# A change to a kernel

A Trainium2 kernel in raw Bass for eight cores. Each change is traced through the code before it is run; then its result is given, and at the end why.

## The reference

~~~python
import jax, jax.numpy as jnp
from jax import lax
import numpy as np
D_MODEL = 1024
BATCH = 8
SEQ = 4096
DEPTH = 1
MLSTM_HEADS = 4
MLSTM_DIM = D_MODEL
MLSTM_HEAD_DIM = MLSTM_DIM // MLSTM_HEADS
MLSTM_CHUNK = 64
CONV_WIDTH = 3
SGU_DIM = D_MODEL
SGU_GROUPS = 8
SGU_GROUP_DIM = SGU_DIM // SGU_GROUPS
SGU_CHUNK = 128
FF_DIM = 4 * D_MODEL
N_BRANCH = 2
N_GATE_ROWS = 4
F_BIAS_LO = 3.0
F_BIAS_HI = 6.0
EPS = 1e-6
IN_SIZES = (2 * MLSTM_DIM, MLSTM_DIM, MLSTM_DIM, SGU_DIM, SGU_DIM, N_BRANCH * D_MODEL, N_GATE_ROWS * MLSTM_HEADS)
D_IN = 2 * MLSTM_DIM + MLSTM_DIM + MLSTM_DIM + SGU_DIM + SGU_DIM + N_BRANCH * D_MODEL + N_GATE_ROWS * MLSTM_HEADS
kernel_name = 'hybrid_mlstm_sgu_block'
def rmsnorm(x, g):
    xf = x.astype(jnp.float32)
    y = xf * lax.rsqrt(jnp.mean(xf * xf, axis=-1, keepdims=True) + EPS)
    return (y * g.astype(jnp.float32)).astype(x.dtype)
def layernorm(x, g, b):
    xf = x.astype(jnp.float32)
    mu = jnp.mean(xf, axis=-1, keepdims=True)
    var = jnp.mean(jnp.square(xf - mu), axis=-1, keepdims=True)
    y = (xf - mu) * lax.rsqrt(var + EPS) * g.astype(jnp.float32) + b.astype(jnp.float32)
    return y.astype(x.dtype)
def modulate(h, shift, scale):
    return h * (1 + scale[:, None, :]) + shift[:, None, :]
def centred_conv(x, w, b):
    pad = CONV_WIDTH // 2
    S = x.shape[1]
    xp = jnp.pad(x, ((0, 0), (pad, pad), (0, 0)))
    y = b
    for j in range(CONV_WIDTH):
        y = y + xp[:, j:j + S, :] * w[j]
    return y
def mlstm_scan(q, k, v, li, lf):
    B, H, S, dk = q.shape
    dv = v.shape[-1]
    L = MLSTM_CHUNK
    NC = S // L
    def chunks(a):
        return jnp.moveaxis(a.reshape((B, H, NC, L) + a.shape[3:]), 2, 0)
    mask = jnp.tril(jnp.ones((L, L), dtype=bool))
    def step(carry, xs):
        C, n, m = carry
        qc, kc, vc, lic, lfc = xs
        b = jnp.cumsum(lfc, axis=-1)
        bL = b[..., -1]
        Dm = b[..., :, None] - b[..., None, :] + lic[..., None, :]
        Dm = jnp.where(mask, Dm, -jnp.inf)
        inter = b + m[..., None]
        m_t = jnp.maximum(inter, jnp.max(Dm, axis=-1))
        w_inter = jnp.exp(inter - m_t)
        P = jnp.exp(Dm - m_t[..., None]) * jnp.einsum('bhtd,bhsd->bhts', qc, kc)
        num = w_inter[..., None] * jnp.einsum('bhtd,bhde->bhte', qc, C) + jnp.einsum('bhts,bhse->bhte', P, vc)
        den = w_inter * jnp.einsum('bhtd,bhd->bht', qc, n) + jnp.sum(P, axis=-1)
        h = num / jnp.maximum(jnp.abs(den), jnp.exp(-m_t))[..., None]
        g = bL[..., None] - b + lic
        m_new = jnp.maximum(bL + m, jnp.max(g, axis=-1))
        wk = jnp.exp(g - m_new[..., None])[..., None] * kc
        decay = jnp.exp(bL + m - m_new)
        C_new = decay[..., None, None] * C + jnp.einsum('bhsd,bhse->bhde', wk, vc)
        n_new = decay[..., None] * n + jnp.sum(wk, axis=-2)
        return (C_new, n_new, m_new), h
    init = (jnp.zeros((B, H, dk, dv), jnp.float32),
            jnp.zeros((B, H, dk), jnp.float32),
            jnp.zeros((B, H), jnp.float32))
    _, hs = lax.scan(step, init, (chunks(q), chunks(k), chunks(v), chunks(li), chunks(lf)))
    return jnp.moveaxis(hs, 0, 2).reshape(B, H, S, dv)
def mlstm_bidirectional(q, k, v, gates):
    fwd = mlstm_scan(q, k, v, gates[0], jax.nn.log_sigmoid(gates[1]))
    flip = lambda a: jnp.flip(a, axis=2)
    bwd = mlstm_scan(flip(q), flip(k), flip(v), flip(gates[2]), flip(jax.nn.log_sigmoid(gates[3])))
    return fwd + flip(bwd)
def spatial_gating(u, v, ln_g, ln_b, w_s, b_s):
    B, S, _ = v.shape
    NC = S // SGU_CHUNK
    vn = layernorm(v, ln_g, ln_b).reshape(B, NC, SGU_CHUNK, SGU_GROUPS, SGU_GROUP_DIM)
    s = jnp.einsum('gpq,bnqgc->bnpgc', w_s, vn) + b_s.T[None, None, :, :, None]
    return u * s.reshape(B, S, SGU_DIM)
def hybrid_layer(x, mod, norm1_g, norm2_g, w_in, b_if, conv_w, conv_b, mh_g,
                 ln_v_g, ln_v_b, w_s, b_s, w_out, w1, w2):
    B, S, _ = x.shape
    H, dh = MLSTM_HEADS, MLSTM_HEAD_DIM
    sh1, sc1, g1, sh2, sc2, g2 = jnp.split(mod, 6, axis=-1)
    h = modulate(rmsnorm(x, norm1_g), sh1, sc1)
    z = h @ w_in
    cuts = []
    acc = 0
    for sz in IN_SIZES[:-1]:
        acc += sz
        cuts.append(acc)
    qk, v_a, o_a, u_b, v_b, mg_pre, if_pre = jnp.split(z, cuts, axis=-1)
    qk = jax.nn.silu(centred_conv(qk, conv_w, conv_b))
    q_a, k_a = jnp.split(qk, 2, axis=-1)
    def heads(a):
        return a.reshape(B, S, H, dh).transpose(0, 2, 1, 3).astype(jnp.float32)
    qh = heads(q_a) * (dh ** -0.5)
    kh = heads(k_a)
    vh = heads(v_a)
    gates = (if_pre.reshape(B, S, N_GATE_ROWS, H) + b_if).transpose(2, 0, 3, 1).astype(jnp.float32)
    hA = mlstm_bidirectional(qh, kh, vh, gates)
    hA = hA * lax.rsqrt(jnp.mean(hA * hA, axis=-1, keepdims=True) + EPS)
    hA = hA.transpose(0, 2, 1, 3).reshape(B, S, MLSTM_DIM) * mh_g.astype(jnp.float32)
    y_a = hA.astype(x.dtype) * jax.nn.sigmoid(o_a)
    y_b = spatial_gating(jax.nn.gelu(u_b, approximate=False), jax.nn.gelu(v_b, approximate=False),
                         ln_v_g, ln_v_b, w_s, b_s)
    gate_a, gate_b = jnp.split(jax.nn.sigmoid(mg_pre), 2, axis=-1)
    mix = gate_a * y_a + gate_b * y_b
    x = x + g1[:, None, :] * (mix @ w_out)
    h2 = modulate(rmsnorm(x, norm2_g), sh2, sc2)
    x = x + g2[:, None, :] * (jnp.square(jax.nn.relu(h2 @ w1)) @ w2)
    return x
def setup_inputs(seed: int = 0) -> dict:
    key = jax.random.key(seed)
    ks = jax.random.split(key, 20)
    D = D_MODEL
    H = MLSTM_HEADS
    nrm = jax.random.normal
    f32 = jnp.float32
    x = nrm(ks[0], (BATCH, SEQ, D), f32)
    c = nrm(ks[1], (BATCH, D), f32)
    w_ada = nrm(ks[2], (DEPTH, D, 6 * D), f32) * (0.5 * D ** -0.5)
    b_ada = 0.01 * nrm(ks[3], (DEPTH, 6 * D), f32)
    norm1_g = 1.0 + 0.01 * nrm(ks[4], (DEPTH, D), f32)
    norm2_g = 1.0 + 0.01 * nrm(ks[5], (DEPTH, D), f32)
    w_in = nrm(ks[6], (DEPTH, D, D_IN), f32) * D ** -0.5
    f_lin = jnp.linspace(F_BIAS_LO, F_BIAS_HI, H, dtype=f32)
    zeros_h = jnp.zeros((H,), f32)
    b_if = jnp.stack([zeros_h, f_lin, zeros_h, f_lin])[None] + 0.1 * nrm(ks[7], (DEPTH, N_GATE_ROWS, H), f32)
    conv_w = nrm(ks[8], (DEPTH, CONV_WIDTH, 2 * MLSTM_DIM), f32) * CONV_WIDTH ** -0.5
    conv_b = 0.01 * nrm(ks[9], (DEPTH, 2 * MLSTM_DIM), f32)
    mh_g = 1.0 + 0.01 * nrm(ks[10], (DEPTH, MLSTM_DIM), f32)
    ln_v_g = 1.0 + 0.01 * nrm(ks[11], (DEPTH, SGU_DIM), f32)
    ln_v_b = 0.01 * nrm(ks[12], (DEPTH, SGU_DIM), f32)
    w_s = nrm(ks[13], (DEPTH, SGU_GROUPS, SGU_CHUNK, SGU_CHUNK), f32) * SGU_CHUNK ** -0.5
    b_s = 1.0 + 0.1 * nrm(ks[14], (DEPTH, SGU_GROUPS, SGU_CHUNK), f32)
    w_out = nrm(ks[15], (DEPTH, D, D), f32) * D ** -0.5
    w1 = nrm(ks[16], (DEPTH, D, FF_DIM), f32) * D ** -0.5
    w2 = nrm(ks[17], (DEPTH, FF_DIM, D), f32) * FF_DIM ** -0.5
    normf_g = 1.0 + 0.01 * nrm(ks[18], (D,), f32)
    return {'x': x, 'c': c, 'w_ada': w_ada, 'b_ada': b_ada, 'norm1_g': norm1_g, 'norm2_g': norm2_g,
            'w_in': w_in, 'b_if': b_if, 'conv_w': conv_w, 'conv_b': conv_b, 'mh_g': mh_g,
            'ln_v_g': ln_v_g, 'ln_v_b': ln_v_b, 'w_s': w_s, 'b_s': b_s, 'w_out': w_out,
            'w1': w1, 'w2': w2, 'normf_g': normf_g}
def reference(x, c, w_ada, b_ada, norm1_g, norm2_g, w_in, b_if, conv_w, conv_b, mh_g,
              ln_v_g, ln_v_b, w_s, b_s, w_out, w1, w2, normf_g):
    c_act = jax.nn.silu(c)
    for l in range(DEPTH):
        mod = c_act @ w_ada[l] + b_ada[l]
        x = hybrid_layer(x, mod, norm1_g[l], norm2_g[l], w_in[l], b_if[l], conv_w[l], conv_b[l],
                         mh_g[l], ln_v_g[l], ln_v_b[l], w_s[l], b_s[l], w_out[l], w1[l], w2[l])
    return rmsnorm(x, normf_g)
~~~

## The kernel

This version passes the check below. Parts that the changes do not touch are left out, as marked.

~~~python
import numpy as np
import ml_dtypes
from contextlib import ExitStack
import concourse.bass as bass
import concourse.mybir as mybir
from concourse.bass_utils import run_bass_kernel_spmd
F32 = mybir.dt.float32
BF16 = mybir.dt.bfloat16
ALU = mybir.AluOpType
AF = mybir.ActivationFunctionType
D = 1024
S = 4096
NT = 32
DIN = 8208
# ... lines 15 to 29 left out
class Op:
    __slots__ = ("eng", "fn", "deps", "gid", "seg", "signal", "dsem", "dval", "count", "occ", "lat",
                 "pos", "fin", "nrem", "succ", "rdy", "waits", "is_bar", "line", "soft", "_excl", "rank")
SYNC_LAT = 0.35
class Sched:
# ... lines 35 to 40 left out
        self.consts = []
    def R(self, *key):
        r = self.res.get(key)
        if r is None:
            r = Res(key)
            self.res[key] = r
        return r
    def op(self, eng, fn, reads=(), writes=(), dsem=None, occ=0.3, lat=None):
# ... lines 49 to 55 left out
        o.dsem = dsem
        o.dval = 0
        o.count = 0
        o.occ = occ
        o.lat = occ if lat is None else lat
# ... lines 61 to 69 left out
        def add(d, is_soft=False):
# ... lines 71 to 74 left out
        if excl:
            reads = [r for r in reads if r.name[0] != "bank"]
        if any(r.name[0] == "consts" for r in reads):
            reads = list(reads) + self.consts
# ... lines 79 to 91 left out
        writes = list(writes) + excl
        if dsem is not None:
            add(dsem.last, is_soft=True)
            dsem.n += 1
            o.dval = 16 * dsem.n
            dsem.last = o
# ... lines 98 to 108 left out
    def alias(self, old, new):
        prev = []
        for key in old:
            r = self.R(*key)
            prev += ([r.lw] if r.lw is not None else []) + r.rd
        prev = list({o.gid: o for o in prev}.values())
        for key in new:
            r = self.R(*key)
            assert r.lw is None and not r.rd, key
            r.rd = list(prev)
    def barrier(self):
        self.seg += 1
    def schedule(self):
# ... lines 122 to 127 left out
        for si, ops in enumerate(segs):
# ... lines 129 to 132 left out
            for o in ops:
                for d in o.deps:
                    d.succ.append(o)
            urgent = si in self.by_rank
            ready = {e: [] for e in ENGS}
            pend = {e: [] for e in ENGS}
            for o in ops:
                if o.nrem == 0:
                    heapq.heappush(pend[o.eng], (0.0, o.gid, o))
            free = {e: 0.0 for e in ENGS}
            seg_order = {e: [] for e in ENGS}
            left = len(ops)
            while left:
                best = None
                for e in ENGS:
                    if ready[e]:
                        st = free[e]
                    elif pend[e]:
                        st = max(pend[e][0][0], free[e])
                    else:
                        continue
                    if best is None or st < best[0]:
                        best = (st, e)
                st, e = best
                while pend[e] and pend[e][0][0] <= st + 1e-9:
                    rt, gid, o = heapq.heappop(pend[e])
                    heapq.heappush(ready[e], ((o.rank, gid, o) if urgent else (rt, gid, o)))
                o = heapq.heappop(ready[e])[2]
                free[e] = st + o.occ
                o.fin = st + o.lat
                seg_order[e].append(o)
                left -= 1
                for sc in o.succ:
                    lat = 0.0 if (sc.eng == o.eng and o.dsem is None) else SYNC_LAT
                    sc.rdy = max(sc.rdy, o.fin + lat)
                    sc.nrem -= 1
                    if sc.nrem == 0:
                        heapq.heappush(pend[sc.eng], (sc.rdy, sc.gid, sc))
            last_dma = {}
            for o in ops:
                if o.dsem is not None:
                    last_dma[o.dsem] = o
            bar = Op()
            bar.eng = "sp"; bar.fn = None; bar.gid = -1; bar.seg = si; bar.signal = False
            bar.dsem = None; bar.dval = 0; bar.count = 0; bar.is_bar = True
            bar.deps = [seg_order[e][-1] for e in ENGS if e != "sp" and seg_order[e]] + list(last_dma.values())
            seg_order["sp"].append(bar)
            if si + 1 < nseg:
                for e in ENGS:
                    if e != "sp":
                        b2 = Op()
                        b2.eng = e; b2.fn = None; b2.gid = -1; b2.seg = si; b2.signal = False
                        b2.dsem = None; b2.dval = 0; b2.count = 0; b2.is_bar = True
# ... lines 186 to 192 left out
        for e in ENGS:
            seen = {}
            for o in order[e]:
                need = {}
                for d in o.deps:
                    if d.gid in getattr(o, "soft", ()):
                        continue
                    if d.dsem is not None:
                        key, val = d.dsem, d.dval
# ... lines 202 to 210 left out
                for key, (val, d) in need.items():
                    seen[key] = val
                    if d.dsem is None:
                        d.signal = True
                    o.waits.append(d)
        for e in ENGS:
            c = 0
            for o in order[e]:
                if o.signal and o.dsem is None:
# ... lines 220 to 222 left out
def build_program(debug=False, stop_after=99):
    nc = bass.Bass("TRN2", target_bir_lowering=False)
    SCH = Sched()
    R = SCH.R
    def din(name, shape, dt=F32):
        return nc.dram_tensor(name, list(shape), dt, kind="ExternalInput").ap()
    x = din("x", [S, D])
    c_b = din("c_b", [128, 8])
    w_ada = din("w_ada", [D, 6 * D])
    b_ada = din("b_ada", [1, 6 * D])
    n1gb = din("n1gb", [128, D])
    n2gp = din("n2gp", [128, 8])
    w_in = din("w_in", [D, DIN])
    bifb = din("bifb", [128, 512])
    cwp = din("cwp", [128, 48])
    cbp = din("cbp", [128, 16])
    mhgb = din("mhgb", [128, D])
    lngb = din("lngb", [128, D])
    lnbb = din("lnbb", [128, D])
    wsT = din("wsT", [128, 1024])
    bsp = din("bsp", [128, 8])
# ... lines 244 to 247 left out
    cmask = din("cmask", [128, 640])
    identb = din("identb", [128, 128], BF16)
    out = nc.dram_tensor("out", [S, D], F32, kind="ExternalOutput").ap()
    sk = "ExternalOutput" if debug else "Internal"
    mod_d = nc.dram_tensor("mod_d", [6 * D], F32, kind=sk).ap()
    mix_d = nc.dram_tensor("mix_d", [S, D], BF16, kind=sk).ap()
    hf_d = [nc.dram_tensor(f"hf{j}_d", [S, 256], F32, kind=sk).ap() for j in range(2)]
    wq_d = [nc.dram_tensor(f"wq{j}_d", [128, 8, 768], BF16, kind=sk).ap() for j in range(4)]
    wg_d = [nc.dram_tensor(f"wg{j}_d", [128, 8, 512], BF16, kind=sk).ap() for j in range(4)]
# ... lines 257 to 261 left out
    with es:
        arena = es.enter_context(nc.sbuf_tensor("arena", [128, ARENA_WORDS], F32))
        ps_all = es.enter_context(nc.psum_tensor("ps", [128, 4096], F32))[:, :]
        banks = [ps_all[:, i * 512:(i + 1) * 512] for i in range(8)]
        esem = {e: es.enter_context(nc.semaphore(f"sem_{e}")) for e in ENGS}
        nsem = [0]
        def new_dsem():
            nsem[0] += 1
            return DSem(es.enter_context(nc.semaphore(f"dsem{nsem[0]}")))
        ptr = [0]
        def alloc(shape, dt=F32):
            n = 1
            for s_ in shape[1:]:
                n *= s_
            nb = n * (4 if dt == F32 else 2)
            nb = (nb + 31) // 32 * 32
            off = ptr[0]
            ptr[0] += nb
            assert (ptr[0] <= top[0] or off >= top[0]) and ptr[0] <= ARENA_WORDS * 4, ("arena overflow", ptr[0], top[0])
            ap = arena[:, off // 4:(off + nb) // 4]
            if dt != F32:
                ap = ap.bitcast(dt)
            ap = ap[:, 0:n]
            if len(shape) == 3:
                ap = ap.rearrange("p (a b) -> p a b", a=shape[1], b=shape[2])
            return ap
# ... lines 288 to 299 left out
        def bank_bf(i):
            return banks[i][:, :].bitcast(BF16)
        def PB(i):
            return R("bank", i)
# ... lines 304 to 307 left out
            return n
        def E(eng, fn, reads=(), writes=(), occ=0.3):
            return SCH.op(eng, fn, reads, writes, occ=occ)
        def DMA(q, o_ap, i_ap, reads, writes, sem, **kw):
            if q == "pool":
                sem = new_dsem()
            nbytes = nfree(o_ap) * o_ap.shape[0] * (4 if o_ap.dtype == F32 else 2)
            return SCH.op(q, lambda e, o_ap=o_ap, i_ap=i_ap, kw=kw: e.dma_start(out=o_ap, in_=i_ap, **kw),
                          reads, writes, dsem=sem, occ=0.4 if q == "sp" else 1.5, lat=3.0 + nbytes / (200e3 if q == 'sp' else 120e3))
        def MMG(items, reads, writes, share=1):
            def fn(e, items=items):
                ins = None
                for (o_, l_, r_, st, sp) in items:
                    ins = e.matmul(o_, l_, r_, start=st, stop=sp)
                return ins
            t = 0.0
            for (o_, l_, r_, st, sp) in items:
                t += max(64, nfree(r_)) * 0.000417 * (4 if l_.dtype == F32 else 1) + 0.0025
            t /= share
            return SCH.op("pe", fn, reads, writes, occ=t, lat=t + 0.15)
# ... lines 328 to 335 left out
        def ACTF(o_, i_, func, reads, writes, eng="act", **kw):
            t = 0.17 + nfree(o_) * 0.000833 + (0.19 if "accum_out" in kw else 0.0)
            t += 0.093 * sum(not isinstance(kw.get(n_, 1.0), float) for n_ in ("scale", "bias"))
            return SCH.op("act", lambda e, o_=o_, i_=i_, func=func, kw=kw: e.activation(o_, i_, func, **kw),
                          reads, writes, occ=t)
# ... lines 341 to 349 left out
        def TT(eng, o_, a_, b_, op, reads, writes):
            return E(eng, lambda e, o_=o_, a_=a_, b_=b_, op=op: e.tensor_tensor(o_, a_, b_, op), reads, writes,
                     0.6 if op == ALU.pow else vcost(eng, o_))
        def STT(o_, a_, sc, b_, op0, op1, reads, writes):
            return E("dve", lambda e, o_=o_, a_=a_, sc=sc, b_=b_, op0=op0, op1=op1:
                     e.scalar_tensor_tensor(o_, a_, sc, b_, op0, op1), reads, writes, vcost("dve", o_))
        def RSTD(ve_ap, out_ap, r_in, r_out):
            return TT("pool", out_ap, ve_ap, neghalf[:, 0:1], ALU.pow, [r_in, RC], [r_out])
        RC = R("consts")
        ident = alloc([128, 128], BF16)
        neghalf = alloc([128, 8])
        n2gs = alloc([128, 8])
        base_ffn = ptr[0]
        cm = alloc([128, 640])
        maskF = cm[:, 0:128]
        maskB = cm[:, 128:256]
        ones = cm[:, 256:384]
        maskFq = cm[:, 384:512]
        maskBq = cm[:, 512:640]
        cB = alloc([128, 8])
        bifs = alloc([128, 512])
# ... lines 371 to 387 stand in the diff
        lgs = alloc([128, D])
        lbs = alloc([128, D])
        A1b = alloc([128, D])
        B1b = alloc([128, D])
        NXB = 3
        xb = [alloc([128, D]) for _ in range(NXB)]
        xsem = [new_dsem() for _ in range(NXB)]
        xh = [alloc([128, D], BF16) for _ in range(2)]
        ss = alloc([128, 64])
        st2 = alloc([128, 4 * 16])
        wg = alloc([128, 8, 16], BF16)
        cact = alloc([128, 8])
        bh = alloc([128, 8])
# ... lines 401 to 451 stand in the diff
            TS("dve", ss[:, 32 + i:33 + i], ss[:, i:i + 1], 1.0 / D, EPS, ALU.mult, ALU.add, [R("ss", i)], [R("ve", i)])
            RSTD(ss[:, 32 + i:33 + i], ss[:, i:i + 1], R("ve", i), R("rs", i))
        def norm1_b(i):
            k3, k2 = i % NXB, i % 2
            e = "dve" if i == 0 else "pool"
            ACTF(xb[k3], xb[k3], AF.Copy, [R("xb", k3), R("rs", i)], [R("xb", k3)], scale=ss[:, i:i + 1])
            TT(e, xb[k3], xb[k3], A1b, ALU.mult, [R("xb", k3), R("A1b")], [R("xb", k3)])
            TT(e, xh[k2], xb[k3], B1b, ALU.add, [R("xb", k3), R("B1b")], [R("xh", k2)])
        def norm1_t(i):
# ... lines 461 to 509 stand in the diff
                 for kc in range(8) for j in range(4)], [R("cact"), R("wst")], [PB(6)], share=3)
# ... lines 511 to 528 stand in the diff
        for i in range(NT):
            k = i % 2
            sb = (i % 4) * 16
            if i + 2 < NT:
# ... lines 533 to 539 stand in the diff
                cs = slice(hh * 512, (hh + 1) * 512)
                ACTF(gv[k][:, cs], banks[2 + hh][:, :], AF.Gelu, [PB(2 + hh)], [R("gv", k, hh)])
                E("dve", lambda e, o_=st2[:, sb + hh * 6:sb + hh * 6 + 6], i_=gv[k][:, cs]: e.bn_stats(o_, i_),
                  [R("gv", k, hh)], [R("st2", i % 4, hh)], 0.7)
            for hh in range(2):
                cs = slice(hh * 512, (hh + 1) * 512)
                ACTF(gu[k][:, cs], banks[hh][:, :], AF.Gelu, [PB(hh)], [R("gu", k, hh)])
# ... lines 547 to 566 left out
            for rnd in range(2):
                MMG([(banks[6][:, (g8 % 4) * 128:(g8 % 4 + 1) * 128], wss[:, g8, :], vn[k][:, g8 * 128:(g8 + 1) * 128],
                      True, True) for g8 in range(4 * rnd, 4 * rnd + 4)], [R("vn", k), R("wss")], [PB(6)])
                for g8 in range(4 * rnd, 4 * rnd + 4):
                    gs = slice(g8 * 128, (g8 + 1) * 128)
                    STT(gu[k][:, gs], banks[6][:, (g8 % 4) * 128:(g8 % 4 + 1) * 128], bh[:, g8:g8 + 1], gu[k][:, gs],
# ... lines 573 to 580 stand in the diff
        if stop_after <= 2:
            return finish(nc, SCH, esem, None)
        gsc = {nm: alloc([128, 128]) for nm in ["uF", "sF", "uB", "sB"]}
        wvi = alloc([128, 256])
        base_heads = ptr[0]
# ... lines 586 to 589 left out
        for (SPx, c0, key) in [(SPf, 4, "SPf"), (SPb, 12, "SPb")]:
# ... lines 591 to 609 left out
        SCH.barrier()
        if stop_after <= 2.2:
            return finish(nc, SCH, esem, None)
        SCH.by_rank.add(SCH.seg)
        ptr[0] = base_heads
# ... lines 615 to 621 left out
        wqkv = alloc([128, 8, 768], BF16)
        wqkv_sem = new_dsem()
        wog = alloc([128, 8, 512], BF16)
        wog_sem = new_dsem()
# ... lines 626 to 629 left out
        hfo_sem = [new_dsem() for _ in range(2)]
        hfi = [alloc([128, 256]) for _ in range(3)]
        hfi_sem = [new_dsem() for _ in range(3)]
# ... lines 633 to 636 left out
        mxo_sem = [new_dsem() for _ in range(2)]
        mhs = [alloc([128, 256]) for _ in range(2)]
        mhs_sem = [new_dsem() for _ in range(2)]
# ... lines 640 to 645 left out
        def load_qkv(h):
            DMA("sp", wqkv, wq_d[h], [R("wq_d", h, j) for j in range(3)], [R("wqkv")], wqkv_sem)
        def load_og(h):
            DMA("sp", wog, wg_d[h], [R("wg_d", h, j) for j in range(2)], [R("wog")], wog_sem)
            DMA("sp", mhs[h % 2], mhgb[:, h * 256:(h + 1) * 256], [], [R("mhs", h % 2)], mhs_sem[h % 2])
        free_slots = list(range(NS))
        slot_of = {}
        BQ = [0, 1]
        BV, BOG, BN, BD = 2, 3, {"F": 4, "B": 5}, 6
        qctr = [0]
        def conv_w(h, ct):
            return (0 if ct < 2 else 8) + h * 2 + (ct % 2)
# ... lines 658 to 664 stand in the diff
                cti = conv_w(h, ct)
                TS("dve", halo[:, ct, 1:8, 0], zz[:, ct, :, 0], cws[:, cti * 3:cti * 3 + 1], None, ALU.mult, None,
                   [PB(BV), RC], [R("halo", ct)])
                TS("dve", halo[:, ct, 0:7, 1], zz[:, ct, :, 1], cws[:, cti * 3 + 2:cti * 3 + 3], None, ALU.mult, None,
                   [PB(BV), RC], [R("halo", ct)])
        def prep_qk(h, b, ct):
            sl = slot_of[(h, b)]
            bk = BQ[qctr[0] % 2]
            a = qctr[0] % 3
            qctr[0] += 1
            cti = conv_w(h, ct)
# ... lines 676 to 682 stand in the diff
            STT(ac[:, 0:511], z[:, 1:512], cws[:, cti * 3 + 2:cti * 3 + 3], ac[:, 0:511], ALU.mult, ALU.add, [PB(bk), RA, RC], [RA])
            TT("dve", ac[:, 0:512:511], ac[:, 0:512:511], halo[:, ct, b, :], ALU.add, [RA, R("halo", ct)], [RA])
            if ct < 2:
                ACTF(qS[sl][:, ct, :], ac, AF.Silu, [RA, RC], [R("q", sl, ct)], bias=cbs[:, cti:cti + 1])
            else:
                ACTF(kTb[b % 2][:, ct - 2, :], ac, AF.Silu, [RA, RC], [R("kT", b % 2, ct - 2)], bias=cbs[:, cti:cti + 1])
        def prep_v(h, b, pr):
# ... lines 690 to 696 stand in the diff
            uF2 = gsc["uF"][:, i0 * 4 + h:i0 * 4 + h + 5:4]
            TT("dve", vS["F"][b % 2][:, 2 * pr:2 * pr + 2, 0:256], v3, uF2.unsqueeze(2).to_broadcast([128, 2, 256]), ALU.mult,
               [PB(BV), RGS], [R("v", "F", b % 2, pr)])
            for j in range(2):
                c_ = (i0 + j) * 4 + h
                ACTF(vS["B"][sl][:, 2 * pr + j, 0:256], banks[BV][:, j * 256:(j + 1) * 256], AF.Copy, [PB(BV), RGS],
                     [R("v", "B", sl, pr)], scale=gsc["uB"][:, c_:c_ + 1])
        def prep_s(h, b):
            sl = slot_of[(h, b)]
            c0 = 4 * b * 4 + h
# ... lines 707 to 775 left out
        def chunk_pair(hF, iF, hB, iB):
# ... lines 777 to 781 left out
            if hF is not None:
                recur("F", hF, iF)
            if hB is not None:
                bsl = slice(iB * 128, (iB + 1) * 128)
# ... lines 786 to 792 stand in the diff
                TS("dve" if hF is None else "pool", tg[k2], tg[k2], 0.5, 0.5, ALU.mult, ALU.add, [RT], [RT])
                TT("pool", y2[k2], tg[k2][:, 0:256], tg[k2][:, 256:512], ALU.mult, [RT], [R("y2", k2)])
                TT("pool", y2[k2], y2[k2], mhs[hB % 2], ALU.mult, [R("y2", k2), R("mhs", hB % 2)], [R("y2", k2)])
            aF = None if hF is None else iF * 4 + hF
            aB = None if hB is None else 128 + iB * 4 + hB
            if aF is None:
# ... lines 799 to 813 left out
            if hF is not None:
                fsl = slice(iF * 128, (iF + 1) * 128)
                ACTF(hfo[k2], banks[BN["F"]][:, 0:256], AF.Copy, [PB(BN["F"]), RSM], [R("hfo", k2)], scale=sml[:, so + 2:so + 3])
                DMA("sp", hf_d[hF % 2][fsl, :], hfo[k2], [R("hfo", k2)], [RHF(hF, iF)], hfo_sem[k2])
            if hB is not None:
                STT(hs[k2], banks[BN["B"]][:, 0:256], sml[:, so + 3:so + 4], hfi[k3], ALU.mult, ALU.add,
                    [PB(BN["B"]), RSM, R("hfi", k3)], [R("hs", k2)])
                RS2 = R("sq", t % NSM)
                ACTF(junk3, hs[k2], AF.Square, [R("hs", k2)], [R("junk3"), RS2], accum_out=sml[:, so + 4:so + 5])
                TS("pool", sml[:, so + 5:so + 6], sml[:, so + 4:so + 5], 1.0 / 256.0, EPS, ALU.mult, ALU.add, [RS2], [RS2])
                RSTD(sml[:, so + 5:so + 6], sml[:, so + 6:so + 7], RS2, RS2)
# ... lines 825 to 837 stand in the diff
            if 1 < hF:
                load_og(hF - 1)
            for k in range(8):
                nxt = hF * 8 + k + 1
                for m in range(4):
                    i = 4 * k + m
                    chunk_pair(hF if hF < 4 else None, i, hF - 1 if hF > 0 else None, NT - 1 - i)
                    if nxt < len(blocks):
# ... lines 846 to 854 stand in the diff
            return finish(nc, SCH, esem, None)
        SCH.by_rank.add(SCH.seg)
        ptr[0] = base_ffn
        top[0] = ARENA_WORDS * 4
        w1s = alloc([128, 64, 512], BF16).rearrange("p (c k) n -> p c k n", c=8)
        w2s = alloc([128, 32, D], BF16)
        wos = alloc([128, 16, 512], BF16).rearrange("p (c k) n -> p c k n", c=2)
        g1s = alloc([128, D])
        g2s = alloc([128, D])
        nfs = alloc([128, D])
        A2p = alloc([128, 8])
        B2p = alloc([128, 8])
        sm4 = alloc([128, 256])
        xg = [alloc([128, 2, D]) for _ in range(2)]
        xg_sem = [[new_dsem() for _ in range(2)] for _ in range(2)]
        mxi = [alloc([128, D], BF16) for _ in range(2)]
        mxi_sem = [new_dsem() for _ in range(2)]
        mai = alloc([128, D], BF16)
        mai_sem = new_dsem()
# ... lines 874 to 879 left out
        ob_sem = [new_dsem() for _ in range(2)]
        gsem = [new_dsem() for _ in range(5)]
        w1sem = [new_dsem() for _ in range(8)]
        w2sem = [new_dsem() for _ in range(8)]
        wosem = [new_dsem() for _ in range(2)]
        NG = S // 256
        out_ops = []
        def load_group(g):
            kg = g % 2
            for s_ in range(2):
                i = 2 * g + s_
                ts_ = slice(i * 128, (i + 1) * 128)
                DMA("sp", mxi[s_], mix_d[ts_, :], [RM(i)], [R("mxi", s_)], mxi_sem[s_])
                DMA("sp", mai, mixa_d[ts_, :], [R("mixa_d", i, hh_) for hh_ in range(4)], [R("mai")], mai_sem)
                DMA("sp", xg[kg][:, s_, :], x[ts_, :], [], [R("xg", kg, s_)], xg_sem[kg][s_])
# ... lines 895 to 918 left out
        def h2_ev(g, s_, kcs):
            kg = g % 2
            for kc in kcs:
                o_, i_ = h2T[kg][:, kc, s_ * 128:(s_ + 1) * 128], bank_bf(2)[:, kc * 128:(kc + 1) * 128]
# ... lines 923 to 949 left out
        def final(g):
            kg = g % 2
            for s_ in range(2):
# ... lines 953 to 960 left out
                ACTF(tf[s_], xg[kg][:, s_, :], AF.Square, [RX], rt + [R("s5", so)], accum_out=sm4[:, so + 3:so + 4])
                TS("dve", sm4[:, so + 4:so + 5], sm4[:, so + 3:so + 4], 1.0 / D, EPS, ALU.mult, ALU.add, [R("s5", so)], [R("v5", so)])
                RSTD(sm4[:, so + 4:so + 5], sm4[:, so + 5:so + 6], R("v5", so), R("r5", so))
                STT(tf[s_], xg[kg][:, s_, :], sm4[:, so + 5:so + 6], nfs, ALU.mult, ALU.mult,
                    [RX, R("r5", so), R("nfs")], rt)
                out_ops.append(DMA("sp", out[ts_, :], tf[s_], rt, [R("out", i)], ob_sem[s_]))
# ... lines 967 to 982 stand in the diff
                  10: [lambda: mix_out(g, 0, 0)], 11: [lambda: mix_out(g, 0, 1)],
                  12: [lambda: resid(g, 0), lambda: mix_out(g, 1, 0)], 13: [lambda: mix_out(g, 1, 1)],
                  17: [lambda: h2_tr(g, 0), lambda: resid(g, 1)], 23: [lambda: h2_tr(g, 1)]}
            for s_ in range(2):
                for kc in range(0, 8, 2):
                    st.setdefault(17 + 6 * s_ + kc // 2, []).append(lambda s_=s_, kc=kc: h2_ev(g, s_, [kc, kc + 1]))
# ... lines 989 to 1017 left out
        return finish(nc, SCH, esem, out_ops)
def finish(nc, SCH, esem, out_ops):
    order = SCH.schedule()
    def replay(e, h):
        for o in order[e]:
            for d in o.waits:
                if d.dsem is not None:
                    h.wait_ge(d.dsem.handle, d.dval)
# ... lines 1026 to 1032 left out
            if o.dsem is not None:
                ins.then_inc(o.dsem.handle, 16)
# ... lines 1035 to 1053 left out
def host_inputs(b, x, c, w_ada, b_ada, norm1_g, norm2_g, w_in, b_if, conv_w, conv_b, mh_g,
# ... lines 1055 to 1061 left out
    cm = np.concatenate([mF, mB, np.ones((128, 128), f), mF / 16.0, mB / 16.0], axis=1)
    cw = np.asarray(conv_w[0], f)
    cwp = np.ascontiguousarray(cw.reshape(3, 16, 128).transpose(2, 1, 0).reshape(128, 48))
    cbp = np.ascontiguousarray(np.asarray(conv_b[0], f).reshape(16, 128).T)
# ... lines 1066 to 1094 left out
~~~

## The check

Each version is built for the chip and then run in the instruction-level simulator with its race detector on. The run must end, and the outputs must be finite and agree with the reference within bounds. A version can fail by a data race, a semaphore race, a deadlock, NaN or inf, wrong values, a read of memory that it has not written, or a refusal by the build. The simulator fills memory that was never written with NaN and refuses most reads of bytes that still belong to an earlier tile. The race detector takes semaphore waits and drains, with what follows from them, as order. Queue order serves between TensorE's matmuls and transposes, except in the row-tile case below; on another engine it does not order a compute instruction's write after an earlier compute instruction's read, whatever the distance. It also counts as data races, when nothing orders them, two engines on one PSUM bank and 32-partition quadrant, reads included; two matmuls from different row tiles of one tiling mode into one bank and quadrant; and two Pool instructions in which different Q7 cores both read or both write the same 16 partitions, the cores being counted from each operand's start partition. A wait on an engine's compute instruction covers its earlier compute instructions. Most reads of SBUF or PSUM bytes last written under another tensor's name are refused, padding included.

## Change 1, to the kernel above

~~~diff
--- before.py
+++ after.py
@@ -371,17 +371,21 @@
         cws = alloc([128, 48])
         cbs = alloc([128, 16])
         bss = alloc([128, 8])
-        for n, (dst, src) in enumerate([(ident, identb), (cm, cmask), (cB, c_b), (bifs, bifb), (cws, cwp), (cbs, cbp),
-                           (bss, bsp), (n2gs, n2gp)]):
-            SCH.consts.append(R("const", n))
-            DMA("sp", dst, src, [], [R("const", n)], new_dsem())
+        consts = [(cB, c_b), (cm, cmask), (ident, identb), (bifs, bifb), (bss, bsp), (cws, cwp), (cbs, cbp), (n2gs, n2gp)]
+        SCH.consts = [R("const", n) for n in range(len(consts))]
+        def load_const(n):
+            DMA("sp", consts[n][0], consts[n][1], [], [R("const", n)], new_dsem())
         E("pool", lambda e: e.memset(neghalf, -0.5), [], [RC])
-        hT = alloc([128, 8, S], BF16)
+        hT = alloc([128, 8 * S], BF16)
+        hT4 = hT.rearrange("p (b k n) -> p b k n", b=8, k=8)
+        def hTt(kc, i):
+            return hT4[:, i // 4, kc, (i % 4) * 128:(i % 4 + 1) * 128]
         base_persist = ptr[0]
         def RH(i):
             return R("hT", i)
         SCH.by_rank.add(SCH.seg)
-        RMOD = R("mod_d")
+        def RMOD(n):
+            return [R("mod_d", n + m, j) for m in range(2) for j in range(4)]
         G = alloc_top([128, 32, 16])
         wsgu = [alloc([128, 8, 512], BF16) for _ in range(6)]
         wss = alloc([128, 8, 128], BF16)
@@ -401,51 +405,60 @@
         bada = alloc([128, 512])
         row = alloc([128, 512])
         wst = alloc([128, 8, 512])
-        base_mod = ptr[0]
-        bsem = new_dsem()
-        msem = new_dsem()
         wasem = [new_dsem() for _ in range(8)]
-        wst2 = wst.rearrange("p a b -> p (a b)")
-        wad = [wsgu[4 + j].bitcast(F32).rearrange("p a b -> p (a b)") for j in range(2)]
-        wad += [wst2[:, 0:2048], wst2[:, 2048:4096]] + [alloc([128, 2048]) for _ in range(4)]
+        hst = [hT[:, j * 8192:(j + 1) * 8192].bitcast(F32) for j in range(1, 4)] + [wst.rearrange("p a b -> p (a b)")]
+        wad = [hst[j // 2][:, (j % 2) * 2048:(j % 2 + 1) * 2048] for j in range(8)]
         n1s = lgs
-        for j in range(4):
-            DMA("sp", bada[32 * j:32 * j + 1, :], b_ada[0:1, j * 512:(j + 1) * 512], [], [R("bada")], new_dsem())
-        ACTF(cact, cB, AF.Silu, [RC], [R("cact")])
+        DMA("pool", wss, wsT.rearrange("p (g q) -> p g q", g=8), [], [R("wss")], None)
+        DMA("pool", wg, w_in[:, 8192:8208].rearrange("(kc p) n -> p kc n", p=128), [], [R("wg")], None)
         def load_x(i):
             DMA("sp", xb[i % NXB], x[i * 128:(i + 1) * 128, :], [], [R("xb", i % NXB)], xsem[i % NXB])
+        load_const(0)
         for kc in range(8):
             DMA("sp", wad[kc], w_ada[kc * 128:(kc + 1) * 128, 0:2048], [], [R("wad", kc)], wasem[kc])
-            if kc == 1:
-                load_x(0)
-                DMA("sp", n1s, n1gb, [], [R("lgs")], msem)
-        load_x(1)
-        def p2_weight_loads():
-            for n, g in enumerate((2, 3, 0, 1, 4, 5)):
-                c0 = 4096 + g * 512 if g < 4 else 7168 + (g - 4) * 512
-                DMA("pool", wsgu[g], w_in[:, c0:c0 + 512].rearrange("(kc p) n -> p kc n", p=128),
-                    [R("wad", 4)] if n == 0 else [], [R("wsgu", g)], None)
-                if n == 2:
-                    DMA("pool", wss, wsT.rearrange("p (g q) -> p g q", g=8), [], [R("wss")], None)
-                    DMA("pool", wg, w_in[:, 8192:8208].rearrange("(kc p) n -> p kc n", p=128), [], [R("wg")], None)
+        load_const(1)
+        for j in range(4):
+            DMA("sp", bada[32 * j:32 * j + 1, :], b_ada[0:1, j * 512:(j + 1) * 512], [], [R("bada", j)], new_dsem())
+        load_x(0)
+        DMA("sp", n1s, n1gb, [], [R("lgs")], new_dsem())
+        load_const(2)
+        ACTF(cact, cB, AF.Silu, [R("const", 0)], [R("cact")])
         for kc in range(8):
             MMG([(banks[0][32 * j:32 * j + 1, 0:512], cact[:, kc:kc + 1], wad[kc][:, j * 512:(j + 1) * 512], kc == 0, kc == 7)
                  for j in range(4)], [R("cact"), R("wad", kc)], [PB(0)], share=3)
-            if kc == 4:
-                for j in range(2):
-                    SCH.alias([("wad", j)], [("wsgu", 4 + j)])
-                p2_weight_loads()
-        lnsem = new_dsem()
+        for j in range(4):
+            SCH.alias([("wad", 2 * j), ("wad", 2 * j + 1)], [("stg", j)])
+        stg_sem = [new_dsem() for _ in range(4)]
+        for n, g in enumerate((2, 3, 0, 1, 4, 5)):
+            b = n % 4
+            c0 = 4096 + g * 512 if g < 4 else 7168 + (g - 4) * 512
+            DMA("sp", hst[b].rearrange("p (k n) -> p k n", k=8), w_in[:, c0:c0 + 512].rearrange("(kc p) n -> p kc n", p=128),
+                [], [R("stg", b)], stg_sem[b])
+            if n == 0:
+                load_x(1)
+            if n == 2:
+                load_x(2)
+                for m in range(3, 8):
+                    load_const(m)
         for j in range(4):
             pr = slice(32 * j, 32 * j + 1)
-            TT("dve", row[pr, :], banks[0][pr, :], bada[pr, :], ALU.add, [PB(0), R("bada")], [R("row", j)])
-            MMG([(banks[1 + j][:, 0:512], ones[pr, 0:128], row[pr, :], True, True)], [R("row", j), RC], [PB(1 + j)])
+            TT("dve", row[pr, :], banks[0][pr, :], bada[pr, :], ALU.add, [PB(0), R("bada", j)], [R("row", j)])
+            MMG([(banks[1 + j][:, 0:512], ones[pr, 0:128], row[pr, :], True, True)], [R("row", j), R("const", 1)], [PB(1 + j)])
         for j in range(2):
             cs = slice(j * 512, (j + 1) * 512)
             ACTF(B1b[:, cs], banks[1 + j][:, :], AF.Copy, [PB(1 + j)], [R("B1b")])
             STT(A1b[:, cs], banks[3 + j][:, :], 1.0, n1s[:, cs], ALU.add, ALU.mult, [PB(3 + j), R("lgs")], [R("A1b")])
-        DMA("sp", lgs, lngb, [R("B1b"), R("A1b")], [R("lgs")], lnsem)
+        DMA("sp", lgs, lngb, [R("B1b"), R("A1b")], [R("lgs")], new_dsem())
         DMA("sp", lbs, lnbb, [], [R("lbs")], new_dsem())
+        def cast_group(n):
+            g = (2, 3, 0, 1, 4, 5)[n]
+            b = n % 4
+            for q in range(4):
+                o_, i_ = wsgu[g].rearrange("p k n -> p (k n)")[:, q * 1024:(q + 1) * 1024], hst[b][:, q * 1024:(q + 1) * 1024]
+                if q % 2:
+                    ACTF(o_, i_, AF.Copy, [R("stg", b)], [R("wsgu", g, q)])
+                else:
+                    E("dve", lambda e, o_=o_, i_=i_: e.tensor_copy(o_, i_), [R("stg", b)], [R("wsgu", g, q)], 0.75)
         def norm1_a(i):
             k3 = i % NXB
             ACTF(xh[i % 2], xb[k3], AF.Square, [R("xb", k3)], [R("xh", i % 2), R("ss", i)], accum_out=ss[:, i:i + 1])
@@ -461,49 +474,42 @@
             k2 = i % 2
             TRG([(bank_bf(7)[:, kc * 128:(kc + 1) * 128], xh[k2][:, kc * 128:(kc + 1) * 128]) for kc in range(8)],
                 [R("xh", k2), RC], [PB(7)])
-            ACTF(hT[:, :, i * 128:(i + 1) * 128], bank_bf(7).rearrange("p (a b) -> p a b", a=8, b=128), AF.Copy,
+            ACTF(hT4[:, i // 4, :, (i % 4) * 128:(i % 4 + 1) * 128], bank_bf(7).rearrange("p (a b) -> p a b", a=8, b=128), AF.Copy,
                  [PB(7)], [RH(i)])
         norm1_a(0)
-        load_x(2)
         norm1_a(1)
         norm1_b(0)
         norm1_t(0)
-        norm1_b(1)
-        norm1_t(1)
-        norm1_a(2)
-        load_x(3)
-        SCH.alias([("wad", kc) for kc in range(2, 8)],
-                  [("sg", k, hh) for k in range(2) for hh in range(2)] + [("gu", k, hh) for k in range(2) for hh in range(2)]
-                  + [("gv", k, hh) for k in range(2) for hh in range(2)] + [("vn", k) for k in range(2)]
-                  + [("mxb",), ("wst",)])
-        ptr[0] = base_mod
+        for n in range(6):
+            cast_group(n)
+            if n == 0:
+                norm1_b(1)
+                norm1_t(1)
+                norm1_a(2)
+                load_x(3)
+        SCH.alias([("stg", 0), ("stg", 1), ("stg", 2)], [("hT", i) for i in range(8, 32)])
+        SCH.alias([("stg", 3)], [("wst",)])
         gu = [alloc([128, D]) for _ in range(2)]
         gv = [alloc([128, D]) for _ in range(2)]
         sg = [alloc([128, D]) for _ in range(2)]
         vn = [alloc([128, D], BF16) for _ in range(2)]
-        mxb = [alloc([128, D], BF16)] * 2
-        mxb_sem = [new_dsem()] * 2
+        mxb_sem = [new_dsem() for _ in range(2)]
         TS("dve", wss, wss, 0.5, None, ALU.mult, None, [R("wss")], [R("wss")])
         TS("dve", bh, bss, 0.5, None, ALU.mult, None, [RC], [R("bh")])
-        precast = []
-        for h in range(4):
-            for j, c0 in enumerate((0, 1024, 2048)):
-                precast.append((wq_d[h][:, :, j * 256:(j + 1) * 256], c0 + h * 256, R("wq_d", h, j)))
-        for h in range(4):
-            for j, c0 in enumerate((3072, 6144)):
-                precast.append((wg_d[h][:, :, j * 256:(j + 1) * 256], c0 + h * 256, R("wg_d", h, j)))
-        def cast_weights(i):
-            if 8 <= i < 8 + len(precast):
-                dst, c0, rr = precast[i - 8]
-                DMA("pool", dst, w_in[:, c0:c0 + 256].rearrange("(kc p) n -> p kc n", p=128), [R("ss", i)], [rr], None)
+        def cast_piece(kind, h, j, after):
+            if kind == "q":
+                dst, c0, rr = wq_d[h][:, :, j * 256:(j + 1) * 256], (0, 1024, 2048)[j] + h * 256, R("wq_d", h, j)
+            else:
+                dst, c0, rr = wg_d[h][:, :, j * 256:(j + 1) * 256], (3072, 6144)[j] + h * 256, R("wg_d", h, j)
+            DMA("pool", dst, w_in[:, c0:c0 + 256].rearrange("(kc p) n -> p kc n", p=128), after, [rr], None)
         wst_sem = new_dsem()
-        b2sem = new_dsem()
-        rowsem = new_dsem()
+        b2sem = [new_dsem() for _ in range(4)]
+        rowsem = [new_dsem() for _ in range(4)]
         def mod_load(n):
             c0 = 2048 + n * 512
             DMA("sp", wst, w_ada[:, c0:c0 + 512].rearrange("(kc p) n -> p kc n", p=128), [R("ss", 3 + 3 * n)], [R("wst")], wst_sem)
             for j in range(4):
-                DMA("sp", bada[32 * j:32 * j + 1, 0:128], b_ada[0:1, c0 + j * 128:c0 + (j + 1) * 128], [], [R("bada")], b2sem)
+                DMA("sp", bada[32 * j:32 * j + 1, 0:128], b_ada[0:1, c0 + j * 128:c0 + (j + 1) * 128], [], [R("bada", j)], b2sem[j])
         def mod_part(n):
             c0 = 2048 + n * 512
             MMG([(banks[6][32 * j:32 * j + 1, 0:128], cact[:, kc:kc + 1], wst[:, kc, j * 128:(j + 1) * 128], kc == 0, kc == 7)
@@ -511,18 +517,18 @@
             for j in range(4):
                 pr = slice(32 * j, 32 * j + 1)
                 TT("dve", row[pr, 0:128], banks[6][pr, 0:128], bada[pr, 0:128], ALU.add,
-                   [PB(6), R("bada")], [R("row", j)])
+                   [PB(6), R("bada", j)], [R("row", j)])
                 DMA("sp", mod_d[c0 + j * 128:c0 + (j + 1) * 128].rearrange("(o n) -> o n", o=1), row[pr, 0:128],
-                    [R("row", j)], [RMOD], rowsem)
+                    [R("row", j)], [R("mod_d", n, j)], rowsem[j])
         def RM(i):
             return R("mix_d", i)
         RG = R("gates")
         def p2_proj(i):
             for g in (2, 3, 0, 1, 4, 5):
-                MMG([(banks[g][:, 0:512], hT[:, kc, i * 128:(i + 1) * 128], wsgu[g][:, kc, :],
-                      kc == 0, kc == 7) for kc in range(8)], [RH(i), R("wsgu", g)], [PB(g)])
+                MMG([(banks[g][:, 0:512], hTt(kc, i), wsgu[g][:, kc, :],
+                      kc == 0, kc == 7) for kc in range(8)], [RH(i)] + [R("wsgu", g, q) for q in range(4)], [PB(g)])
         def p2_gates(i):
-            MMG([(banks[6][:, 0:16], hT[:, kc, i * 128:(i + 1) * 128], wg[:, kc, :], kc == 0, kc == 7)
+            MMG([(banks[6][:, 0:16], hTt(kc, i), wg[:, kc, :], kc == 0, kc == 7)
                  for kc in range(8)], [RH(i), R("wg")], [PB(6)])
             TT("dve", G[:, i, :], banks[6][:, 0:16], bifs[:, i * 16:(i + 1) * 16], ALU.add, [PB(6), RC], [RG])
         p2_proj(0)
@@ -533,7 +539,8 @@
                 norm1_b(i + 2)
             if i + 3 < NT:
                 norm1_a(i + 3)
-                cast_weights(i + 3)
+                if 20 <= i < 23:
+                    cast_piece("q", 0, i - 20, [R("ss", i)])
             if i + 4 < NT:
                 load_x(i + 4)
             for hh in range(2):
@@ -573,8 +580,8 @@
                         ALU.add, ALU.mult, [PB(6), R("bh"), R("gu", k, g8 // 4)], [R("gu", k, g8 // 4)])
             ryb = [R("gu", k, 0), R("gu", k, 1)]
             rsg = [R("sg", k, 0), R("sg", k, 1)]
-            STT(mxb[k], sg[k], 1.0, gu[k], ALU.add, ALU.mult, ryb + rsg, [R("mxb")])
-            DMA("sp", mix_d[i * 128:(i + 1) * 128, :], mxb[k], [R("mxb")], [RM(i)], mxb_sem[k])
+            STT(vn[k], sg[k], 1.0, gu[k], ALU.add, ALU.mult, ryb + rsg, [R("vn", k)])
+            DMA("sp", mix_d[i * 128:(i + 1) * 128, :], vn[k], [R("vn", k)], [RM(i)], mxb_sem[k])
         SCH.barrier()
         ptr[0] = base_persist
         top[0] = ARENA_WORDS * 4
@@ -658,7 +665,7 @@
         def halo_part(h):
             for ct in range(4):
                 MMG([(banks[BV][:, ct * 14:(ct + 1) * 14].rearrange("p (b n) -> p b n", b=7), wqkv[:, kc, ct * 128:(ct + 1) * 128],
-                      hT[:, kc, 511:4095].rearrange("p (b n) -> p b n", n=512)[:, :, 0:2], kc == 0, kc == 7)
+                      hT[:, 511 + kc * 512:511 + kc * 512 + 28672].rearrange("p (b n) -> p b n", n=4096)[:, :, 0:3586:3585], kc == 0, kc == 7)
                      for kc in range(8)], [RH(i) for i in range(NT)] + [R("wqkv")], [PB(BV)])
             zz = banks[BV][:, 0:56].rearrange("p (c b n) -> p c b n", c=4, b=7)
             for ct in range(4):
@@ -676,7 +683,7 @@
             ac = acc[a]
             RA = R("acc", a)
             z = banks[bk]
-            MMG([(z[:, 0:512], wqkv[:, kc, ct * 128:(ct + 1) * 128], hT[:, kc, b * 512:(b + 1) * 512], kc == 0, kc == 7)
+            MMG([(z[:, 0:512], wqkv[:, kc, ct * 128:(ct + 1) * 128], hT4[:, b, kc, :], kc == 0, kc == 7)
                  for kc in range(8)], [RH(4 * b + j) for j in range(4)] + [R("wqkv")], [PB(bk)])
             ACTF(ac, z[:, 0:512], AF.Copy, [PB(bk), RC], [RA], scale=cws[:, cti * 3 + 1:cti * 3 + 2])
             STT(ac[:, 1:512], z[:, 0:511], cws[:, cti * 3:cti * 3 + 1], ac[:, 1:512], ALU.mult, ALU.add, [PB(bk), RA, RC], [RA])
@@ -690,7 +697,7 @@
             sl = slot_of[(h, b)]
             for j in range(2):
                 i = 4 * b + 2 * pr + j
-                MMG([(banks[BV][:, j * 256:(j + 1) * 256], hT[:, kc, i * 128:(i + 1) * 128], wqkv[:, kc, 512:768],
+                MMG([(banks[BV][:, j * 256:(j + 1) * 256], hTt(kc, i), wqkv[:, kc, 512:768],
                       kc == 0, kc == 7) for kc in range(8)], [RH(i), R("wqkv")], [PB(BV)])
             i0 = 4 * b + 2 * pr
             v3 = banks[BV].rearrange("p (a b) -> p a b", a=2)
@@ -786,7 +793,7 @@
                 k3 = t % 3
                 DMA("sp", hfi[k3], hf_d[hB % 2][bsl, :], [RHF(hB, iB)], [R("hfi", k3)], hfi_sem[k3])
                 recur("B", hB, iB)
-                MMG([(banks[BOG][:, 0:512], hT[:, kc, bsl], wog[:, kc, :], kc == 0, kc == 7) for kc in range(8)],
+                MMG([(banks[BOG][:, 0:512], hTt(kc, iB), wog[:, kc, :], kc == 0, kc == 7) for kc in range(8)],
                     [RH(iB), R("wog")], [PB(BOG)])
                 RT = R("tg", k2)
                 ACTF(tg[k2], banks[BOG][:, 0:512], AF.Tanh, [PB(BOG)], [RT], scale=0.5)
@@ -825,13 +832,14 @@
                 STT(mxo[k2], hs[k2], sml[:, so + 6:so + 7], y2[k2], ALU.mult, ALU.mult,
                     [R("hs", k2), RS2, R("y2", k2)], [R("mxo", k2)])
                 DMA("sp", mixa_d[bsl, hB * 256:(hB + 1) * 256], mxo[k2], [R("mxo", k2)], [R("mixa_d", iB, hB)], mxo_sem[k2])
+        pieces = [("g", 0, 0), ("g", 0, 1), ("q", 1, 0), ("q", 1, 1), ("q", 1, 2), ("q", 2, 0), ("q", 2, 1), ("q", 2, 2),
+                  ("g", 1, 0), ("g", 1, 1), ("q", 3, 0), ("q", 3, 1), ("q", 3, 2), ("g", 2, 0), ("g", 2, 1), ("g", 3, 0), ("g", 3, 1)]
         casts = [(wo_d[j], w_out[:, j * 512:(j + 1) * 512].rearrange("(kc p) n -> p kc n", p=128), R("wo_d", j))
                  for j in range(2)]
         for j in range(8):
             casts.append((w1_d[j], w1[:, j * 512:(j + 1) * 512].rearrange("(kc p) n -> p kc n", p=128), R("w1_d", j)))
             casts.append((w2_d[j], w2[j * 512:(j + 1) * 512, :].rearrange("(f p) n -> p f n", p=128), R("w2_d", j)))
         blocks = [(h, b) for h in range(4) for b in range(8)]
-        load_og(0)
         for m in range(4):
             prep_part(0, 0, m)
         for hF in range(5):
@@ -846,9 +854,14 @@
                         prep_part(blocks[nxt][0], blocks[nxt][1], m)
                 if hF > 0:
                     free_slots.append(slot_of[(hF - 1, 7 - k)])
-                if nxt >= 6 and nxt < 6 + len(casts):
-                    dst, src, rr = casts[nxt - 6]
-                    DMA("pool", dst, src, [R("P", "F", (nxt % 8) % 2)], [rr], None)
+                pace = [R("P", "F", (nxt % 8) % 2)]
+                for kind, h_, j_ in pieces[2 * nxt - 2:2 * nxt]:
+                    cast_piece(kind, h_, j_, pace)
+                if nxt == 5:
+                    load_og(0)
+                if nxt >= 10 and nxt < 10 + len(casts):
+                    dst, src, rr = casts[nxt - 10]
+                    DMA("pool", dst, src, pace, [rr], None)
         SCH.barrier()
         ptr[0] = 0
         if stop_after <= 3:
@@ -967,16 +980,16 @@
         load_group(0)
         DMA("sp", wos[:, 0], wo_d[0], [R("wo_d", 0)], [R("wos", 0)], wosem[0])
         DMA("sp", wos[:, 1], wo_d[1], [R("wo_d", 1)], [R("wos", 1)], wosem[1])
-        DMA("sp", g1s, mod_d[2048:3072].partition_broadcast(128), [RMOD], [R("g1s")], gsem[0])
-        DMA("sp", A2p, mod_d[4096:5120].rearrange("(c p) -> p c", p=128), [RMOD], [R("A2p")], gsem[1],
+        DMA("sp", g1s, mod_d[2048:3072].partition_broadcast(128), RMOD(0), [R("g1s")], gsem[0])
+        DMA("sp", A2p, mod_d[4096:5120].rearrange("(c p) -> p c", p=128), RMOD(4), [R("A2p")], gsem[1],
             allow_slow_non_contiguous=True)
-        DMA("sp", B2p, mod_d[3072:4096].rearrange("(c p) -> p c", p=128), [RMOD], [R("B2p")], gsem[2],
+        DMA("sp", B2p, mod_d[3072:4096].rearrange("(c p) -> p c", p=128), RMOD(2), [R("B2p")], gsem[2],
             allow_slow_non_contiguous=True)
         STT(A2p, A2p, 1.0, n2gs, ALU.add, ALU.mult, [R("A2p"), RC], [R("A2p")])
         for c in range(8):
             DMA("sp", w1s[:, c], w1_d[c], [R("w1_d", c)], [R("w1s", c)], w1sem[c])
             DMA("sp", w2s[:, 4 * c:4 * c + 4, :], w2_d[c], [R("w2_d", c)], [R("w2s", c)], w2sem[c])
-        DMA("sp", g2s, mod_d[5120:6144].partition_broadcast(128), [RMOD], [R("g2s")], gsem[3])
+        DMA("sp", g2s, mod_d[5120:6144].partition_broadcast(128), RMOD(6), [R("g2s")], gsem[3])
         DMA("sp", nfs, nfgb, [], [R("nfs")], gsem[4])
         def p4_steps(g):
             st = {1: [lambda: load_group(g)], 6: [lambda: mix_tr(g, 0)], 8: [lambda: mix_tr(g, 1)],
~~~

### Trace

1. The diff, hunk by hunk.
- Constants: `consts` reordered with `load_const(n)`. `hT` becomes flat `[128, 8*S]`, viewed as block, kc, column by `hT4` and `hTt`. `RMOD(n)` becomes eight keys.
- Prologue: `wad` moves into `hst[0..2]` (hT elements 8192..32767) and `hst[3]` (wst). The `wsgu` Pool loads become fp32 sp loads into `stg` 0..3 plus `cast_group`. `bada` keys are split.
- norm1 start: casts interleaved, aliases to `hT` 8..31 and `wst`. `mxb` goes. `cast_piece`, `b2sem`, `rowsem` per j.
- mod_part, p2_proj, p2_gates: new keys and hT reads.
- Phase 2 loop: q pieces at i = 20..22; the mix tile is stored from `vn[k]`.
- Heads: `halo_part`, `prep_qk`, `prep_v` and the og matmul use the new hT layout. `pieces`, a later `load_og(0)`, `casts` from nxt 10.
- FFN: mod_d readers use `RMOD(n)`.

2. Layout of hT. Block b takes 8*512 = 4096 elements, kc takes 512 of them. Tile i = 0 is block 0; tile 8 starts block 2 at element 8192; tile 31 lies in block 7, ending at 32768. `norm1_t` writes `hT4[:, i // 4, :, ...]` as [128, 8, 128], matching `hTt(kc, i)`. `prep_qk` reads `hT4[:, b, kc, :]`, 512 contiguous columns. These agree.

3. Does the halo view stay in bounds? For kc = 7 it starts at 511+3584 = 4095 and ends at 4095+28672 = 32767, below 32768. 28672 = 7*4096. `0:3586:3585` gives offsets 0 and 3585. For kc = 0, b = 0: element 511 (the last column of block 0) and 4096 (the first column of block 1, kc 0). The last, kc = 7, b = 6, reaches 4095+24576+3585 = 32256 = 7*4096+7*512. Correct pairs, count 2, so the output shape of 7 by 2 still matches.

4. wad. `hst[j]` are 8192 bf16 = 4096 fp32 each; `wad[j]` is 2048 of them, as `w_ada[..., 0:2048]` needs. Tiles 0 and 1 of hT are at elements below 4096, disjoint from the staging. `SCH.alias([("wad", 2*j), ("wad", 2*j+1)], [("stg", j)])` comes after all eight matmul groups were recorded, so the first load of each stg depends on the wad readers. Covered.

5. The staging loop. `for n, g in enumerate((2, 3, 0, 1, 4, 5))` with `b = n % 4` issues six DMAs, all recorded in this one loop:
- n=0, g=2, columns 5120: stg 0
- n=1, g=3, columns 5632: stg 1
- n=2, g=0, columns 4096: stg 2
- n=3, g=1, columns 4608: stg 3
- n=4, g=4, columns 7168: stg 0
- n=5, g=5, columns 7680: stg 1
Is `cast_group(0)` recorded between n=0 and n=4? The body of the loop holds only the DMA, `load_x(1)`, `load_x(2)` and `load_const`. `cast_group` is defined later and first called in `for n in range(6): cast_group(n)`, after `norm1_t(0)`. So no reader of stg 0 stands between its two writes.

6. Consequence through the tracker. `DMA(... [], [R("stg", b)], stg_sem[b])` for n=4 becomes the last writer of stg 0. `alias` shows that a resource holds one `lw` and its readers. `cast_group(0)` has g = 2, b = 0 and reads `[R("stg", 0)]`, thus it depends on the n=4 load with dval 32, not the n=0 load. It copies w_in columns 7168..7679 into `wsgu[2]`. Likewise `cast_group(1)` puts 7680..8191 in `wsgu[3]`. `cast_group(2)` and `(3)` get their own data; `cast_group(4)` and `(5)` are right. All schedules respect this, since the dependency follows recorded order.

7. Could the n=4 load fail to be ordered after n=0, making a race instead? It writes the same resource, whose last writer is n=0. The lines that add the write dependencies (79 to 91) are left out. The printed `add(dsem.last, is_soft=True)` is soft, and soft gids are skipped in the waits; whether a hard edge on the same op overrides it is not printed. Two loads on one semaphore need the first's full count before a dependent one, as the Trainium skill's DMA page says under "Two DMAs through the same engine are not ordered". The hard write-after-write edge is the tracker's evident purpose, so the race stays only a small doubt.

8. Effect on numbers. `p2_proj` uses `wsgu[2]` and `wsgu[3]` for banks 2 and 3, which the loop feeds to Gelu into `gv`. Those should be v_b (columns 5120..6143) and are now the gate_b pre-activations (7168..8191). Layernorm and spatial mixing then act on wrong values of ordinary size: finite, yet unrelated to v_b. y_b is wrong in every row and reaches out through mix, w_out and the residual.

9. Remaining prologue. The alias of stg 0..2 to hT 8..31 and of stg 3 to wst follows all casts, and neither key was used earlier, so the assertion holds. `norm1_t(8)` and `mod_load(0)` wait on cast readers. Constants 3..7 are recorded in the loop at n=2, before any RC reader; `cact` reads const 0 and the ones matmul const 1, both already loaded. `load_x(3)` takes xb 0 after `norm1_b(0)` is recorded.

10. Are the cast operands legal? Each cast covers [128, 1024] fp32 in SBUF to bf16 in SBUF, on DVE or ACT, in contiguous quarters, and p2_proj reads all four `("wsgu", g, q)` keys.

11. Space. gu, gv, sg and vn follow wst with no pointer reset: 24 KiB + 4 KiB, against 24 + 4 + 2 KiB before and a 32 KiB wad area. It shrinks.

12. vn as the mix tile. Its write lists `R("vn", k)`, ordering it after the spatial matmuls that read it and before the DMA read; the next tile using slot k waits for that DMA by the same key.

13. mod_d. `RMOD(0)`, `(2)`, `(4)`, `(6)` cover columns 2048, 3072, 4096, 5120 with two 512 parts of four keys each, the right ranges.

14. Pieces. q of head 1 is at indices 2..4, recorded by nxt 3, while head 1 block 0 is prepared at nxt 8. g of head 0 is at nxt 1, `load_og(0)` at nxt 5, and its first reader at hF = 1. g of head 3 ends at index 16, nxt 9; `load_og(3)` is at hF = 4. `casts` has 18 entries, nxt 10..27, within 40. No early reader.

15. Weighing: one fault is certain from the printed lines, the staging slots 0 and 1 overwritten by groups 4 and 5 before groups 2 and 3 are cast. Nothing printed points to a build refusal or an unwritten read first. A semaphore or data race on the back-to-back stg loads is a minor alternative. The forecast is finite but wrong output.

Verdict before the run: it gives wrong values (chance of passing: 3 in 100).

### Result

The version gave wrong values.

~~~text
output 0 (8, 4096, 1024): relative error 1.743e-01 (under 2e-2 is asked for); farthest at (3, 3735, 465): 2.203718662261963 for -0.6471913456916809
~~~

## Trying a fix

Steps 5 and 6 found it: the 1.743e-01 on output 0, against 2e-2, fits `wsgu[2]` and `wsgu[3]` cast from groups 4 and 5. The repair must record each reload of `stg` 0 and 1 after the casts that read its first load.

~~~diff
--- before.py
+++ after.py
@@ -430,9 +430,12 @@
             SCH.alias([("wad", 2 * j), ("wad", 2 * j + 1)], [("stg", j)])
         stg_sem = [new_dsem() for _ in range(4)]
-        for n, g in enumerate((2, 3, 0, 1, 4, 5)):
+        def stage_group(n):
+            g = (2, 3, 0, 1, 4, 5)[n]
             b = n % 4
             c0 = 4096 + g * 512 if g < 4 else 7168 + (g - 4) * 512
             DMA("sp", hst[b].rearrange("p (k n) -> p k n", k=8), w_in[:, c0:c0 + 512].rearrange("(kc p) n -> p kc n", p=128),
                 [], [R("stg", b)], stg_sem[b])
+        for n in range(4):
+            stage_group(n)
             if n == 0:
                 load_x(1)
@@ -483,4 +486,6 @@
         for n in range(6):
             cast_group(n)
+            if n < 2:
+                stage_group(n + 4)
             if n == 0:
                 norm1_b(1)
~~~

Each `stg` slot now runs load, four casts, reload, casts, so every group reaches its own `wsgu`. The reload waits for both casting engines, which also orders its increment of `stg_sem[b]` after the earlier waits. The aliases still follow all casts, and no space is added. The remaining risk is a second fault, in the left-out lines or the later layout changes, that the wrong values hid; the trace's checks make it modest. Chance of passing: 88 in 100.

The patched version passed the check.

The pass confirms that each group's columns reach its own `wsgu`; the patched version was not run on a chip. The patch cures the fault. Groups 4 and 5 no longer load ahead of the casts of groups 2 and 3, since they reuse those groups' slots. "Each `stg` slot now runs load, four casts, reload, casts" is true of slots 0 and 1; slots 2 and 3 load once. The reload's waits rest on left-out lines.

## Why change 1 failed

The rule is that a reader depends on the last writer recorded before it. The lines that add this dependency are left out, but `alias` shows the single `lw` kept for each resource, and the repair, which only moves the recording of two loads, bears it out. Before the change each group had its own Pool load straight into its own `wsgu[g]`, with no shared staging. A chip would meet the same fault, since the program itself copies the wrong columns.

The trace in hindsight. The forecast was right. Steps 5 and 6 decided it and hold: they compare each slot's writes and reads in recorded order. Step 8 carries the fault to v_b correctly. Step 7 rested on left-out lines for the hard write-after-write edge; the failing run reports no race there, which fits that edge but does not show the lines. The other risks examined, the halo view, the aliases, the `mod_d` keys and the cast pieces, stand unchanged in the patched version, which passed.

To carry over. Where slots are reused under a tracker that follows recorded order, list each slot's writes and reads in that order and check that every read of a load is recorded before the slot's next write; otherwise the tracker can synchronise the wrong data without any race.
